# A change to a kernel

A Trainium2 kernel in raw Bass. Each change is traced through the code before it is run; then its result is given, and at the end why.

## The inputs

From the reference program:

~~~python
D_MODEL = 1024
BATCH = 1
SEQ = 1024
DEPTH = 1
ATT_HEADS = 16
ATT_HEAD_DIM = 64
KV_LATENT = 128
IDX_HEADS = 8
IDX_DIM = 64
TOPK_MAX = 256
Q_BLOCK = 128
REL_BUCKETS = 32
REL_MAX_DIST = 128
SSM_INNER = 2 * D_MODEL
SSM_HEAD_DIM = 64
SSM_HEADS = SSM_INNER // SSM_HEAD_DIM
SSM_GROUPS = 4
SSM_HEADS_PER_GROUP = SSM_HEADS // SSM_GROUPS
SSM_STATE = 128
SSM_CONV = 4
SSM_CHUNK = 128
SSM_XBC = SSM_INNER + 2 * SSM_GROUPS * SSM_STATE
FFN_DIM = 2816
FFN_CONV = 3
EPS = 1e-6
IN_SPLITS = (
    ATT_HEADS * ATT_HEAD_DIM,
    KV_LATENT,
    IDX_HEADS * IDX_DIM,
    IDX_DIM,
    IDX_HEADS,
    SSM_INNER,
    SSM_XBC,
    SSM_HEADS,
    D_MODEL,
    D_MODEL,
)
IN_COLS = sum(IN_SPLITS)
MEM_TOKENS = 256
ROPE_THETA = 10000.0
RMS_EPS = 1e-6
NEG_INF = -1e30
MLA_HEADS = 8
Q_LORA = 256
KV_LORA = 128
MLA_NOPE = 64
MLA_ROPE = 32
MLA_QK = MLA_NOPE + MLA_ROPE
MLA_V = 64
MLA_W = MLA_HEADS * MLA_V
DIFF_HEADS = 4
DIFF_D = 32
DIFF_V = 2 * DIFF_D
MEM_HEADS = 4
def setup_inputs(seed=0):
    out = dict(first_inputs(seed))
    for name, value in second_inputs(seed + 1).items():
        if name != "x":
            out[name + "_2"] = value
    return out
def setup_inputs(seed=0):
    import zlib
    import numpy as np
    out = dict(_drawn_inputs(seed))
    spreads = {}
    factors = {'kv_norm': 5.002,
     'conv_ssm_b': 6.474,
     'conv_ffn_b': 7.479,
     'norm_g_2': 8.0,
     'mla_q_norm_g_2': 8.0,
     'mla_kv_norm_g_2': 8.0,
     'mla_qn_g_2': 8.0,
     'mla_kn_g_2': 8.0,
     'diff_qn_g_2': 8.0,
     'diff_kn_g_2': 8.0,
     'diff_lambda_2': 3.97,
     'diff_subln_g_2': 8.0,
     'mem_norm_g_2': 8.0,
     'mem_qn_g_2': 8.0,
     'mem_kn_g_2': 8.0}
    for name, (base, spread) in spreads.items():
        noise = np.random.default_rng([zlib.crc32(name.encode()), seed]).standard_normal(out[name].shape)
        drawn = base * np.exp(spread * noise) if base else spread * noise
        out[name] = __import__('jax').numpy.asarray(drawn.astype(out[name].dtype))
    for name, factor in factors.items():
        out[name] = (out[name] * factor).astype(out[name].dtype)
    return out
~~~

## The kernel

This version passes the check below. Parts that the changes do not touch are left out, as marked.

~~~python
import math
from contextlib import ExitStack
import numpy as np
import concourse.bass as bass
from concourse import mybir
F32 = mybir.dt.float32
BF16 = mybir.dt.bfloat16
I32 = mybir.dt.int32
F32R = mybir.dt.float32r
ALU = mybir.AluOpType
ACT = mybir.ActivationFunctionType
AX = mybir.AxisListType
P = 128
S = 1024
D = 1024
TT = S // P
KT = D // P
EPS = 1e-6
HEADS, HD = 16, 64
# ... lines 20 to 22 left out
INNER = 2048
SSMH = 32
GROUPS = 4
HPG = SSMH // GROUPS
CONV = 4
FFN = 2816
FT = FFN // P
XT = (INNER + 2 * GROUPS * 128) // P
O_Q, O_C, O_QI, O_KI, O_WI, O_Z, O_X, O_DT, O_GA, O_GS = (
# ... lines 32 to 34 left out
MLAH, NOPE, ROPE, MQK = 8, 64, 32, 96
DH, DD = 8, 32
# ... lines 37 to 41 left out
Kf = 1024
# ... lines 43 to 52 left out
def hybrid_two_blocks(nc, t):
    ctx = ExitStack()
    with ctx:
        def sb(name, shape, dt=F32):
            return ctx.enter_context(nc.sbuf_tensor(name, shape, dt))
        def sem(name):
            return ctx.enter_context(nc.semaphore(name))
# ... lines 60 to 62 left out
        def rounded(off):
            if off not in rounded_tiles:
                rounded_tiles[off] = nc.alloc_sbuf_tensor_at(f"rounded{off}", [P, Kf], F32R,
                                                             offset=arena_at + int(off * Kf) * 4)
            return rounded_tiles[off][:, :]
        def at(off, *shape):
            o, n = int(off * Kf), int(np.prod(shape))
            v = arena[:, o:o + n]
            if len(shape) == 2:
                v = v.rearrange("p (a b) -> p a b", b=shape[1])
            if len(shape) == 3:
                v = v.rearrange("p (a b c) -> p a b c", b=shape[1], c=shape[2])
            return v
        ident = sb("ident", [P, P])
        tri = sb("tri", [P, P])
        after = sb("after", [P, P])
# ... lines 79 to 82 left out
        cols = sb("cols", [P, 4, P])
# ... lines 84 to 108 left out
        def dram(name, shape):
            return nc.dram_tensor(name, shape, F32, kind="Internal").ap()
# ... lines 111 to 116 stand in the diff
        psum = ctx.enter_context(nc.psum_tensor("psum", [P, 8, 512], F32))
# ... lines 118 to 122 left out
        tile_of, before = {}, {}
        def bank(name, n=1):
            b = turn[0] if turn[0] + n <= 8 else 0
            turn[0] = (b + n) % 8
            before[name] = owner[b:b + n]
            used[b] += 1
            owner[b:b + n] = [(b, used[b])] * n
            tile_of[name] = (b, used[b], n)
            return psum_of(name)
        def psum_of(name):
            b, _, n = tile_of[name]
            return psum[:, b, :] if n == 1 else psum[:, b:b + n, :].rearrange("p a b -> p (a b)")
        def full(name):
            return filled[tile_of[name][0]]
        def completed(name):
            return filled[tile_of[name][0]], tile_of[name][1]
        def empty(name):
            return evacuated[tile_of[name][0]]
        def written(name):
            return evacuated[tile_of[name][0]], tile_of[name][1] + 1
        def vacated(name, k=0):
            b, count = before[name][k]
            return evacuated[b], count + 1
# ... lines 146 to 151 left out
        spent_by = {}
        def weight(name, pieces, gate=0, split=False):
# ... lines 154 to 166 left out
        def loaded(name):
            i, count = weights[name]
            return wslot_in[i], count
        def weight_at(name, n):
            base = arena[:, (41 + weights[name][0]) * Kf:(42 + weights[name][0]) * Kf]
            return base[:, 0:(Kf // n) * n].rearrange("p (a b) -> p a b", b=n)
        def split(name):
# ... lines 174 to 180 stand in the diff
        w_in2 = kp(t["w_in_2"][0])
        def w_cols(name, w, k0, kn, lo, n, gate=0, split=False):
            weight(name, [(kn, n, 0, n, w[:, k0:k0 + kn, lo:lo + n])], gate, split)
        def w_wide(name, w, kn, lo, n, gate=0, split=False):
            for k in range(0, kn, 2):
                w_cols((name, k), w, k, 2, lo, n, gate, split)
# ... lines 187 to 189 left out
        w_cols("c", w_in, 0, 8, O_C, LAT)
        weight("small", [(8, 40, 0, 8, w_in[:, :, O_WI:O_WI + 8]), (8, 40, 8, 40, w_in[:, :, O_DT:O_DT + 32])])
# ... lines 192 to 212 stand in the diff
            w_cols(("up", j, 1), w_up, 0, 8, FFN + P * j, P, split=True)
# ... lines 214 to 218 left out
        for c, (lo, n) in enumerate(IN2):
# ... lines 220 to 227 left out
        squared = sem("squared")
# ... lines 229 to 232 left out
        relu_used = sem("relu_used")
        exp_ready = sem("exp_ready")
        out_ready = sem("out_ready")
        phase_done = sem("phase_done")
        z_out = [sem(f"z_out{i}") for i in range(4)]
        hT_out = sem("hT_out")
# ... lines 239 to 247 stand in the diff
        step_made = sem("step_made")
# ... lines 249 to 252 left out
        gated = sem("gated")
# ... lines 254 to 261 stand in the diff
        high_made = sem("high_made")
        parts_made = sem("parts_made")
        mem_in = sem("mem_in")
# ... lines 265 to 271 stand in the diff
        w_small_in = sem("w_small_in")
# ... lines 273 to 278 left out
        hT = at(0, KT, S)
        x_tok = at(8, TT, D)
        hs = at(16, 2, D)
        qT = at(8, KT, S)
        attT = qT
# ... lines 284 to 297 left out
        bias_row = at(38.75, 384 // 2 * 2)
# ... lines 299 to 314 stand in the diff
        zc = [at(10 + 2 * n, INNER) for n in range(2)]
# ... lines 316 to 318 left out
        btok = [at(43 + 0.5 * n, 512) for n in range(2)]
# ... lines 320 to 330 stand in the diff
        actT = at(16, FT, S)
        act_parts = [[[rounded(off + n) for n in range(2)] for off in offs]
# ... lines 333 to 353 left out
        squared_n = {}
# ... lines 355 to 379 left out
        sq_order = ([("x", i) for i in range(TT)] + [("ssd", c) for c in range(TT)] + [("h2", i) for i in range(TT)]
                    + [("mem", i) for i in range(2)])
# ... lines 382 to 388 stand in the diff
        def parts(name):
            return parts_made, part_order.index(name) + 1
        def down_step(c, k):
            return c * (FT - 1) + k + 1
# ... lines 393 to 443 left out
        def _(pe):
            def mm(out, lhsT, rhs, start=True, stop=True):
                return pe.matmul(out, lhsT, rhs, start=start, stop=stop)
# ... lines 447 to 455 left out
            def stationary_weights(name, wnames, xT, both=False):
# ... lines 457 to 462 left out
                for half in range(2):
# ... lines 464 to 475 left out
                    if not both:
                        last.then_inc(full((*name, half)), 1)
# ... lines 478 to 489 stand in the diff
                pe.wait_ge(*vacated(name))
                pe.wait_ge(*vacated(name, 1))
                n = 0
                for wn in wnames:
# ... lines 494 to 507 stand in the diff
                ws = [weight_at((name, k), n) for k in range(0, kn, 2)]
                for tt in range(TT):
                    out = bank((*name, tt))
                    pe.wait_ge(*vacated((*name, tt)))
                    for k in range(kn):
                        last = mm(out[:, 0:n], xT[:, k, tt * P:(tt + 1) * P], ws[k // 2][:, k % 2, :],
# ... lines 514 to 520 stand in the diff
                for s in range(n + 4):
                    if s < n:
                        u = units[s]
                        out = bank(("S", base + s), 1 if u["nk"] <= 4 else 2)
                        pe.wait_ge(*vacated(("S", base + s)))
# ... lines 526 to 563 left out
            def norm_tiles(key, src, n0, tiles, before=None):
                for tt in tiles:
                    pe.wait_ge(scaled, n0 + tt + 1)
                    for half in range(2):
                        four((key, tt, half), [src[:, tt % 2, (4 * half + n) * P:(4 * half + n + 1) * P] for n in range(4)])
# ... lines 569 to 578 left out
            for tt in range(TT):
                out = bank(("c", tt))
                pe.wait_ge(*vacated(("c", tt)))
                for k in range(KT):
                    mm(out[:, 0:LAT], hT[:, k, tt * P:(tt + 1) * P], wc[:, k, :], k == 0, k == KT - 1)
# ... lines 584 to 590 stand in the diff
                pe.wait_ge(*written(("qi", j, 1)))
# ... lines 592 to 603 left out
            for wn, key in (("w_uk", "ukT"), ("w_uv", "uvT")):
                pe.wait_ge(*loaded(wn))
# ... lines 606 to 616 stand in the diff
                for half in range(2):
                    out = bank(("kT", j, half))
                    pe.wait_ge(*vacated(("kT", j, half)))
                    mm(out, ukT[:, j * P:(j + 1) * P], ckvT[:, half * 512:half * 512 + 512]).then_inc(full(("kT", j, half)), 1)
# ... lines 621 to 629 left out
            def att_transposed(i):
                pe.wait_ge(*written(("O", HEADS * i + HEADS - 1)))
                for half in range(2):
                    four(("aT", i, half), [att[:, 0, (4 * half + n) * P:(4 * half + n + 1) * P] for n in range(4)])
            attend(units1, 0, att_transposed)
# ... lines 635 to 641 stand in the diff
                here = slice(c * P, (c + 1) * P)
# ... lines 643 to 675 left out
            for n in range(NG + 4):
# ... lines 677 to 689 left out
                if n >= 4 and (n - 4) % GROUPS == 3:
                    cc = (n - 4) // GROUPS
                    pe.wait_ge(ynorm, cc + 1)
                    for q in range(4):
# ... lines 694 to 725 stand in the diff
# ... lines 726 to 732 left out
            def memory():
# ... lines 734 to 740 left out
                for tt in range(2):
                    out = bank(("mem", tt))
                    pe.wait_ge(*vacated(("mem", tt)))
                    for k in range(KT):
# ... lines 745 to 751 stand in the diff
                outs = [bank(("dn", c, tt)) for tt in range(TT)]
                for tt in range(TT):
                    pe.wait_ge(*vacated(("dn", c, tt)))
                for k in range(FT):
# ... lines 756 to 759 left out
                    pe.wait_ge(*parts(("act", c, k)))
                    for tt in range(TT):
                        here = slice(tt * P, (tt + 1) * P)
                        last = three(outs[tt], ah[:, here], al[:, here], wh[:, k % 2, :], wl[:, k % 2, :],
                                     k == 0, k == FT - 1)
# ... lines 765 to 775 stand in the diff
            for tt in range(TT):
                for half in range(2):
                    pe.wait_ge(*written(("h3", tt, half)))
# ... lines 779 to 831 left out
        def _(sp):
# ... lines 833 to 848 left out
            def relative_bias():
# ... lines 850 to 854 left out
                sp.dma_start(biasT, src).then_inc(bias_in, 16)
            def gate_rows():
                sp.wait_ge(phase_done, 4 * 3)
                for c in range(TT):
                    if c >= 2:
# ... lines 860 to 885 stand in the diff
                    sp.dma_start(dst, src).then_inc(wslot_in[slot], 16)
                if n == len(order) - 1:
                    sp.dma_start(xo.rearrange("p a n -> p (a n)"), x3_d).then_inc(back_in[3], 16)
# ... lines 889 to 893 left out
        def _(pool):
# ... lines 895 to 900 left out
            def split_weights(*names):
                for name in names:
                    raw = weight_at(name, P)
                    high_part, low_part = parts_at(name, P)
                    pool.wait_ge(*loaded(name))
                    pool.tensor_copy(high_part, raw)
                    pool.drain()
                    pool.tensor_tensor(out=low_part, in0=raw, in1=high_part.bitcast(F32),
                                       op=ALU.subtract).then_inc(weights_split, 1)
# ... lines 910 to 923 left out
# ... lines 924 to 937 stand in the diff
            for n in range(NG + 4):
# ... lines 939 to 945 left out
                if n >= 6 and (n - 6) % GROUPS == 0:
# ... lines 947 to 954 stand in the diff
            for j in range(FT):
                split_weights(("up", j, 0), ("up", j, 1))
# ... lines 957 to 983 left out
        def _(act):
            def copy(out, name, src=None, func=ACT.Copy, scale=1.0):
                act.wait_ge(*completed(name))
                src = psum_of(name) if src is None else src
                act.activation(out, src, func, scale=scale).then_inc(empty(name), 1)
            def high_part(out, src):
                return act.activation(out, src, ACT.Copy).then_inc(high_made, 1)
            def square_sum(name, src, junk, k=None):
                act.drain()
                ins = act.activation(junk, src, ACT.Square, accum_out=stat_of(name, k))
                return ins
            def scale_tile(name, key, src, buf, tt, first=False):
                if not first and tt >= 2:
                    act.wait_ge(*completed((key, tt - 2, 1)))
                act.wait_ge(*rooted(name))
                r = stat_of(name)
                act.activation(buf[:, tt % 2, :], src, ACT.Copy, scale=r).then_inc(scaled, 1)
# ... lines 1001 to 1022 left out
            for i in range(2, TT):
                for h in range(IDXH):
                    if n >= 2:
                        act.wait_ge(relu_used, n - 1)
# ... lines 1027 to 1040 stand in the diff
                for tt in range(TT):
                    slot = n % 4
                    if n >= 4:
                        act.wait_ge(z_out[slot], 16 * (n // 4))
                    copy(zbuf[:, slot, :], ("z", c, tt), func=ACT.Silu)
# ... lines 1046 to 1060 stand in the diff
                for half in range(2):
                    copy(kT[:, j, half * 512:half * 512 + 512], ("kT", j, half))
            def attend(units, base):
                n = len(units)
                for s in range(n + 3):
# ... lines 1066 to 1075 left out
                    if 0 <= s - 3 and units[s - 3]["ph"] == "a" and units[s - 3]["h"] == HEADS - 1:
                        i = units[s - 3]["i"]
# ... lines 1078 to 1083 stand in the diff
                            act.wait_ge(*completed(("O", g - 3)))
                        pT = rings_of(g)[2][g % 3]
                        for grp in range(last_group(u) + 1):
# ... lines 1087 to 1108 stand in the diff
            for n in range(NG + 4):
# ... lines 1110 to 1127 left out
                if n >= 7 and (n - 7) % GROUPS == 0:
                    cc = (n - 7) // GROUPS
                    for q in range(4):
                        act.wait_ge(*completed(("yt", cc, q)))
                        src = psum_of(("yt", cc, q))
                        for m in range(4):
                            ins = act.activation(yT[:, 4 * q + m, cc * P:(cc + 1) * P], src[:, m * P:(m + 1) * P], ACT.Copy,
                                                 scale=cols[:, 1, 4 * q + m:4 * q + m + 1])
# ... lines 1136 to 1156 stand in the diff
                high_part(h2hi[k], h2T[:, k, :])
            for j in range(FT):
                act.wait_ge(*written(("ug", j)))
# ... lines 1160 to 1176 left out
                        scale_tile(("mem", tt), "mx", memx[:, tt, :], hs3, tt)
# ... lines 1178 to 1262 left out
        def _(dve):
            def tt_(out, a, b, op):
                return dve.tensor_tensor(out=out, in0=a, in1=b, op=op)
            def stt(out, a, scalar, b, op0, op1):
                return dve.scalar_tensor_tensor(out=out, in0=a, scalar=scalar, in1=b, op0=op0, op1=op1)
            def mean(name, n):
                v = stat_of(name)
                dve.tensor_scalar(v, v, 1.0 / n, EPS, ALU.mult, ALU.add).then_inc(mean_ready, 1)
            def heads(ap, n):
                return ap.rearrange("p (h c) -> p h c", h=n)
            def with_gain(key, dst, m, col, tiles):
                for tt in tiles:
                    for half in range(2):
                        dve.wait_ge(*completed((key, tt, half)))
# ... lines 1277 to 1282 stand in the diff
            src = psum_of("cols")
            for m, r in enumerate(COL_ROWS):
                ins = dve.tensor_copy(cols[:, m, 0:r], src[:, m * P:m * P + r])
            ins.then_inc(empty("cols"), 1)
# ... lines 1287 to 1304 left out
            for i in range(2, TT):
                nk = (i + 1) * P
                sc = scores[:, score_off[i]:score_off[i] + nk]
                for h in range(IDXH):
                    dve.wait_ge(*written(("ix", i, h)))
                    w = craw[:, i, LAT + h:LAT + h + 1]
                    if h == 0:
                        dve.tensor_scalar(sc, rel[:, n % 2, 0:nk], w, None, ALU.mult).then_inc(relu_used, 1)
                    else:
                        stt(sc, rel[:, n % 2, 0:nk], w, sc, ALU.mult, ALU.add).then_inc(relu_used, 1)
                    dve.drain()
# ... lines 1316 to 1321 stand in the diff
                with dve.Fori(0, TOPK // 8):
# ... lines 1323 to 1364 left out
            def attend(units, base):
                n = len(units)
                for s in range(n + 3):
# ... lines 1368 to 1381 left out
                    if s >= 3:
# ... lines 1383 to 1400 left out
                        else:
# ... lines 1402 to 1404 left out
                            else:
                                tt_(r, r, lam[:, 4:5], ALU.mult)
                                dve.drain()
                                ins = stt(d, o, r, d, ALU.mult, ALU.add)
                        ins.then_inc(empty(("O", g)), 1)
# ... lines 1410 to 1428 stand in the diff
            tri4 = bc(tri[:, :], GROUPS, 1)
            def ssd_front(c):
                for g in range(GROUPS):
                    dve.wait_ge(*completed(("xt", c, g)))
# ... lines 1433 to 1476 left out
            for n in range(NG + 3):
# ... lines 1478 to 1488 left out
                if n >= 6 and (n - 6) % GROUPS == 0:
                    cc = (n - 6) // GROUPS
                    dve.wait_ge(squared, squared_n[("ssd", cc)])
                    mean(("ssd", cc), INNER // GROUPS)
                    y = heads(yb[cc % 2], GROUPS)
                    dve.wait_ge(*rooted(("ssd", cc)))
# ... lines 1495 to 1510 stand in the diff
                part = x[:, tt, c * 512:(c + 1) * 512]
                dve.wait_ge(*completed((key, c, tt)))
# ... lines 1513 to 1531 stand in the diff
                dve.wait_ge(silu_made, j + 1)
# ... lines 1533 to 1750 left out
~~~

## The check

Each version is built for the chip and then run in the instruction-level simulator with its race detector on. The run must end, and the outputs must be finite and agree with the reference within bounds. A version can fail by a data race, a semaphore race, a deadlock, NaN or inf, wrong values, a read of memory that it has not written, or a refusal by the build. The simulator fills memory that was never written with NaN and refuses most reads of bytes that still belong to an earlier tile. The race detector takes semaphore waits and drains, with what follows from them, as order. Queue order serves between TensorE's matmuls and transposes, except in the row-tile case below; on another engine it does not order a compute instruction's write after an earlier compute instruction's read, whatever the distance. It also counts as data races, when nothing orders them, two engines on one PSUM bank and 32-partition quadrant, reads included; two matmuls from different row tiles of one tiling mode into one bank and quadrant; and two Pool instructions in which different Q7 cores both read or both write the same 16 partitions, the cores being counted from each operand's start partition. A wait on an engine's compute instruction covers its earlier compute instructions. Most reads of SBUF or PSUM bytes last written under another tensor's name are refused, padding included.

## Change 1, to the kernel above

~~~diff
--- before.py
+++ after.py
@@ -111,6 +111,7 @@
         hT_d = dram("hT_d", [P, KT * S])
         attT_d = dram("attT_d", [P, KT * S])
         z_d = dram("z_d", [S, INNER])
+        gate_d = dram("gate_d", [2, KT, P, S])
         bias_d = dram("bias_d", [HEADS, P, 384])
         x1_d = dram("x1_d", [P, TT * D])
         x3_d = dram("x3_d", [P, TT * D])
@@ -174,7 +175,7 @@
             return weights_split, split_order.index(name) + 1
         def parts_at(name, n):
             i = weights[name][0]
-            return [rounded(41 + s).rearrange("p (a b) -> p a b", b=n) for s in (i + 1, i)]
+            return [rounded(41 + s)[:, 0:(Kf // n) * n].rearrange("p (a b) -> p a b", b=n) for s in (i + 1, i)]
         def kp(ap):
             return ap.rearrange("(k p) n -> p k n", p=P)
         w_in = kp(t["w_in"][0])
@@ -192,21 +193,23 @@
         for n in ("w_uk", "w_uv"):
             w_cols(n, t[n][0].rearrange("h d c -> (h d) c").rearrange("(k p) n -> p k n", p=P), 0, 8, 0, LAT)
         for j in range(8):
-            w_cols(("q", j), w_in, 0, 8, O_Q + P * j, P)
+            w_cols(("q", j), w_in, 0, 8, O_Q + P * j, P, split=True)
         for c in range(4):
-            w_wide(("z", c), w_in, 8, O_Z + 512 * c, 512)
+            w_wide(("z", c), w_in, 8, O_Z + 512 * c, 512, split=True)
+        for g, o in enumerate((O_GS, O_GA)):
+            for j in range(KT):
+                w_cols(("gate", g, j), w_in, 0, 8, o + P * j, P, split=True)
         PH_SSM, PH_MERGE, PH_OUT2 = 2, 4, 10
         for j in range(XT):
-            w_cols(("x", j), w_in, 0, 8, O_X + P * j, P, PH_SSM)
+            w_cols(("x", j), w_in, 0, 8, O_X + P * j, P, PH_SSM, True)
         w_so, w_ao, w_o = kp(t["w_ssm_out"][0]), kp(t["w_att_out"][0]), kp(t["w_out"][0])
+        for half in range(2):
+            for j in range(KT):
+                w_cols(("so", half, j), w_so, 8 * half, 8, P * j, P, PH_MERGE, True)
         for j in range(KT):
-            w_cols(("so", j, 0), w_so, 0, 8, P * j, P, PH_MERGE)
-            w_cols(("so", j, 1), w_so, 8, 8, P * j, P, PH_MERGE)
-            w_cols(("gs", j), w_in, 0, 8, O_GS + P * j, P, PH_MERGE)
-            w_cols(("ga", j), w_in, 0, 8, O_GA + P * j, P, PH_MERGE)
-            w_cols(("ao", j), w_ao, 0, 8, P * j, P, PH_MERGE)
+            w_cols(("ao", j), w_ao, 0, 8, P * j, P, PH_MERGE, True)
         for c in range(2):
-            w_wide(("o", c), w_o, 8, 512 * c, 512)
+            w_wide(("o", c), w_o, 8, 512 * c, 512, split=True)
         w_up, w_dn = kp(t["w_ffn_up"][0]), kp(t["w_ffn_down"][0])
         for j in range(FT):
             w_cols(("up", j, 0), w_up, 0, 8, P * j, P, split=True)
@@ -239,9 +242,6 @@
         attT_out = sem("attT_out")
         bias_out = sem("bias_out")
         bias_in = sem("bias_in")
-        conv_ready = sem("conv_ready")
-        conv_used = sem("conv_used")
-        u_used = sem("u_used")
         dt_made = sem("dt_made")
         dt_steps = sem("dt_steps")
         z_in = [sem(f"z_in{i}") for i in range(2)]
@@ -254,8 +254,10 @@
         ynorm = sem("ynorm")
         back_in = [sem(f"back_in{i}") for i in range(6)]
         x_again = sem("x_again")
-        gate_made = sem("gate_made")
+        gate_out = [sem(f"gate_out{i}") for i in range(2)]
+        gate_in = sem("gate_in")
         merged_ready = sem("merged_ready")
+        rows_spent = sem("rows_spent")
         resid = sem("resid")
         x1_out = sem("x1_out")
         silu_made = sem("silu_made")
@@ -265,7 +267,6 @@
         nf_in = sem("nf_in")
         x3_out = sem("x3_out")
         pos_in = sem("pos_in")
-        pads = sem("pads")
         dn_spent = sem("dn_spent")
         angle = sem("angle")
         trig = sem("trig")
@@ -299,16 +300,19 @@
         craw = at(39.5, TT, 168)
         rel = at(16, 2, S)
         kT, v = at(16, KT, S), at(41, TT, D)
-        dtmp = [at(23 + 0.25 * n, TT * SSMH) for n in range(4)]
+        hAhi, hAlo = [[rounded(off + k) for k in range(KT)] for off in (16, 0)]
+        gate_stage = at(37.5, 2, S)
+        dtmp = [at(25 + 0.25 * n, TT * SSMH) for n in range(4)]
         def rings(l_off, p_offs, pt_off):
             return ([at(l_off + n, S) for n in range(2)], [at(q, S) for q in p_offs],
                     [at(pt_off + n, S) for n in range(3)])
         A1 = rings(25, (27, 28, 38.5), 35.5)
         att = at(39.5, 1, D)
-        uB = [at(8 + 1.25 * n, 3 + S) for n in range(2)]
-        accB = [at(11 + n, S) for n in range(2)]
+        hBhi, hBlo = [[rounded(off + k) for k in range(KT)] for off in (8, 0)]
         xsT, bT, cT = at(16, 16, S), at(32, 4, S), at(36, 4, S)
         yT = xsT
+        def xbc_at(j):
+            return xsT[:, j, :] if j < 16 else bT[:, j - 16, :] if j < 20 else cT[:, j - 20, :]
         xdt = [at(0 + 2 * n, INNER) for n in range(2)]
         yb = [at(4 + 2 * n, INNER) for n in range(2)]
         state = at(8, INNER)
@@ -320,11 +324,14 @@
         cbm = [at(44 + 0.5 * n, 512) for n in range(2)]
         yoff = at(45, 512)
         junk = at(45.5, 512)
-        hTd, attTd = at(0, KT, S), at(8, KT, S)
+        yhi, ylo = [[rounded(off + k) for k in range(2 * KT)] for off in (0, 16)]
+        attTd = at(0, KT, S)
+        ahi, alo = [[rounded(off + k) for k in range(KT)] for off in (16, 0)]
         mergedT = at(32, KT, S)
-        gate_s = at(40, S)
-        x1 = at(0, TT, D)
-        hsE, junkE = at(16, 2, D), at(18, D)
+        mhi, mlo = [[rounded(off + k) for k in range(KT)] for off in (24, 32)]
+        gate = at(40, S)
+        x1, x1E = at(0, TT, D), at(16, TT, D)
+        hsE, junkE = at(24, 2, D), at(40, D)
         h2T = at(8, KT, S)
         h2hi, h2lo = [[rounded(off + k) for k in range(KT)] for off in (0, 8)]
         accF = [at(38 + n, S) for n in range(2)]
@@ -382,7 +389,8 @@
         for n in range(TT + 2):
             sq_order += ([("x3", n)] if n < TT else []) + ([("h3", n - 2)] if n >= 2 else [])
         squared_n = {name: n + 1 for n, name in enumerate(sq_order)}
-        part_order = [("h2", k) for k in range(KT)]
+        part_order = [(key, k) for key, n in (("hA", KT), ("hB", KT), ("y", 2 * KT), ("att", KT), ("m", KT), ("h2", KT))
+                      for k in range(n)]
         part_order += [("act", c, k) for c in range(2) for k in range(FT)]
         def high(name):
             return high_made, part_order.index(name) + 1
@@ -478,12 +486,12 @@
                 if both:
                     last.then_inc(full(name), 1)
                 for wn in wnames:
-                    spent_by[wn] = name if both else (*name, 1)
+                    spent_by[wn] = completed(name if both else (*name, 1))
             def three(out, whigh, wlow, xhigh, xlow, first, last):
                 mm(out, whigh, xlow, first, False)
                 mm(out, whigh, xhigh, False, False)
                 return mm(out, wlow, xhigh, False, last)
-            def stationary_parts(name, wnames, xhigh, xlow, key=None):
+            def stationary_parts(name, wnames, xhigh, xlow, key=None, n0=0):
                 for wn in wnames:
                     pe.wait_ge(*split(wn))
                 out2 = bank(name, 2)
@@ -494,14 +502,14 @@
                     wh, wl = parts_at(wn, P)
                     for k in range(8):
                         if key is not None:
-                            pe.wait_ge(*parts((key, n)))
+                            pe.wait_ge(*parts((key, n0 + n)))
                         for lo in (0, 512):
-                            last = three(out2[:, lo:lo + 512], wh[:, k, :], wl[:, k, :], xhigh[n][:, lo:lo + 512],
-                                         xlow[n][:, lo:lo + 512], n == 0, n == 8 * len(wnames) - 1)
+                            last = three(out2[:, lo:lo + 512], wh[:, k, :], wl[:, k, :], xhigh[n0 + n][:, lo:lo + 512],
+                                         xlow[n0 + n][:, lo:lo + 512], n == 0, n == 8 * len(wnames) - 1)
                         n += 1
                 last.then_inc(full(name), 1)
                 for wn in wnames:
-                    spent_by[wn] = name
+                    spent_by[wn] = completed(name)
             def token_rows(name, n, kn, xT):
                 for k in range(0, kn, 2):
                     pe.wait_ge(*loaded((name, k)))
@@ -514,7 +522,30 @@
                                   k == 0, k == kn - 1)
                     last.then_inc(full((*name, tt)), 1)
                 for k in range(0, kn, 2):
-                    spent_by[(name, k)] = (*name, TT - 1)
+                    spent_by[(name, k)] = completed((*name, TT - 1))
+            rows_step = [0]
+            def token_rows_parts(name, n, kn, xhigh, xlow, key=None):
+                outs = [bank((*name, tt)) for tt in range(TT)]
+                for tt in range(TT):
+                    pe.wait_ge(*vacated((*name, tt)))
+                for k in range(kn):
+                    if k % 2 == 0:
+                        pe.wait_ge(*split((name, k)))
+                    wh, wl = parts_at((name, k - k % 2), n)
+                    if key is not None:
+                        pe.wait_ge(*parts((key, k)))
+                    for tt in range(TT):
+                        here = slice(tt * P, (tt + 1) * P)
+                        last = three(outs[tt][:, 0:n], xhigh[k][:, here], xlow[k][:, here], wh[:, k % 2, :], wl[:, k % 2, :],
+                                     k == 0, k == kn - 1)
+                        if k == kn - 1:
+                            last.then_inc(full((*name, tt)), 1)
+                    if k == kn - 1:
+                        spent_by[(name, k - 1)] = completed((*name, TT - 1))
+                    elif k % 2:
+                        last.then_inc(rows_spent, 1)
+                        rows_step[0] += 1
+                        spent_by[(name, k - 1)] = rows_spent, rows_step[0]
             def attend(units, base, after_block):
                 n = len(units)
                 pending = None
@@ -584,7 +615,7 @@
                 for k in range(KT):
                     last = mm(out[:, LAT:LAT + 40], hT[:, k, tt * P:(tt + 1) * P], wsm[:, k, :], k == 0, k == KT - 1)
                 last.then_inc(full(("c", tt)), 1)
-            spent_by["c"] = spent_by["small"] = ("c", TT - 1)
+            spent_by["c"] = spent_by["small"] = completed(("c", TT - 1))
             for half in range(2):
                 pe.wait_ge(*written(("ki", half)))
             for j in range(4):
@@ -606,11 +637,14 @@
                 w = weight_at(wn, P)
                 for half in range(2):
                     four((key, half), [w[:, 4 * half + n, :] for n in range(4)])
-                spent_by[wn] = (key, 1)
+                spent_by[wn] = completed((key, 1))
             for j in range(8):
-                stationary_weights(("q", j), [("q", j)], hT)
+                stationary_parts(("q", j), [("q", j)], hAhi, hAlo, "hA" if j == 0 else None)
             for c in range(4):
-                token_rows(("z", c), 512, 8, hT)
+                token_rows_parts(("z", c), 512, 8, hAhi, hAlo)
+            for g in range(2):
+                for j in range(KT):
+                    stationary_parts(("gate", g, j), [("gate", g, j)], hAhi, hAlo)
             end_phase(pe)
             pe.wait_ge(phase_done, 4 * 1)
             for j in range(8):
@@ -635,7 +669,7 @@
             end_phase(pe)
             pe.wait_ge(phase_done, 4 * 2)
             for j in range(XT):
-                stationary_weights(("xc", j), [("x", j)], hT)
+                stationary_parts(("xc", j), [("x", j)], hBhi, hBlo, "hB" if j == 0 else None)
             end_phase(pe)
             pe.wait_ge(phase_done, 4 * 3)
             def ssd_front(c):
@@ -694,32 +728,16 @@
                         four(("yt", cc, q), [yb[cc % 2][:, (4 * q + m) * P:(4 * q + m + 1) * P] for m in range(4)])
             end_phase(pe)
             pe.wait_ge(phase_done, 4 * 4)
+            for half in range(2):
+                for j in range(KT):
+                    stationary_parts(("so", half, j), [("so", half, j)], yhi, ylo, "y" if j == 0 else None, 8 * half)
             for j in range(KT):
-                stationary_weights(("so", j), [("so", j, 0), ("so", j, 1)], yT, True)
-                if j == 0:
-                    for s in back_in[0:2]:
-                        pe.wait_ge(s, 16)
-                stationary_weights(("gs", j), [("gs", j)], hTd, True)
-                stationary_weights(("ga", j), [("ga", j)], hTd, True)
-                stationary_weights(("ao", j), [("ao", j)], attTd, True)
+                stationary_parts(("ao", j), [("ao", j)], ahi, alo, "att" if j == 0 else None)
             end_phase(pe)
             pe.wait_ge(phase_done, 4 * 5)
-            pe.wait_ge(merged_ready, KT)
-            token_rows(("o", 0), 512, 8, mergedT)
-            for k in range(0, 8, 2):
-                pe.wait_ge(*loaded((("o", 1), k)))
-            ws = [weight_at((("o", 1), k), 512) for k in range(0, 8, 2)]
-            for tt in range(TT + 2):
-                if tt < TT:
-                    out = bank(("o", 1, tt))
-                    pe.wait_ge(*vacated(("o", 1, tt)))
-                    for k in range(KT):
-                        last = mm(out, mergedT[:, k, tt * P:(tt + 1) * P], ws[k // 2][:, k % 2, :], k == 0, k == KT - 1)
-                    last.then_inc(full(("o", 1, tt)), 1)
-                if tt >= 2:
-                    norm_tiles("h2", hsE, TT, [tt - 2])
-            for k in range(0, 8, 2):
-                spent_by[(("o", 1), k)] = ("o", 1, TT - 1)
+            for c in range(2):
+                token_rows_parts(("o", c), 512, 8, mhi, mlo, "m" if c == 0 else None)
+            norm_tiles("h2", hsE, TT, range(TT))
             for tt in range(TT):
                 for half in range(2):
                     pe.wait_ge(*written(("h2", tt, half)))
@@ -745,7 +763,7 @@
                         last = mm(out, memT[:, k, tt * P:(tt + 1) * P], ws[k // 2][:, k % 2, :], k == 0, k == KT - 1)
                     last.then_inc(full(("mem", tt)), 1)
                 for k in range(0, 8, 2):
-                    spent_by[("mem", k)] = ("mem", 1)
+                    spent_by[("mem", k)] = completed(("mem", 1))
                 pe.wait_ge(sq_ready, 1)
                 four(("kmT",), [memkv[:, n % 2, (n // 2) * P:(n // 2 + 1) * P] for n in range(4)])
             for c in range(2):
@@ -765,11 +783,11 @@
                         if k == FT - 1:
                             last.then_inc(full(("dn", c, tt)), 1)
                     if k == FT - 1:
-                        spent_by[(("dn", c), k - 1)] = ("dn", c, TT - 1)
+                        spent_by[(("dn", c), k - 1)] = completed(("dn", c, TT - 1))
                     else:
                         last.then_inc(dn_spent, 1)
                         if k % 2:
-                            spent_by[(("dn", c), k - 1)] = down_step(c, k)
+                            spent_by[(("dn", c), k - 1)] = dn_spent, down_step(c, k)
                 if c == 0:
                     memory()
             norm_tiles("h3", hs3, 2 * TT + 2, range(TT))
@@ -860,26 +878,25 @@
                         sp.wait_ge(gated, c - 1)
                     sp.dma_start(zc[c % 2], z_d[c * P:(c + 1) * P, :]).then_inc(z_in[c % 2], 16)
             def branch_inputs():
-                sp.dma_start(hTd.rearrange("p k s -> p (k s)"), hT_d).then_inc(back_in[0], 16)
+                sp.wait_ge(*completed(("so", 0, KT - 1)))
                 sp.dma_start(attTd.rearrange("p k s -> p (k s)"), attT_d).then_inc(back_in[1], 16)
+            def tokens_again():
+                sp.wait_ge(phase_done, 4 * 1)
+                sp.dma_start(hT.rearrange("p k s -> p (k s)"), hT_d).then_inc(back_in[0], 16)
             def residual():
-                sp.wait_ge(phase_done, 4 * 5)
-                sp.dma_start(x1, t["x"][0].rearrange("(a p) n -> p a n", p=P)).then_inc(x_again, 16)
+                sp.wait_ge(*completed(("ao", KT - 1)))
+                sp.dma_start(x1E, t["x"][0].rearrange("(a p) n -> p a n", p=P)).then_inc(x_again, 16)
             def mla_weights():
                 sp.wait_ge(phase_done, 4 * 8)
                 sp.dma_start(wuq, kp(t["w_uq_2"][0])).then_inc(w_small_in, 16)
                 sp.dma_start(wukv, t["w_ukv_2"][0]).then_inc(w_small_in, 16)
-            ahead = {"w_uk": relative_bias, ("so", 0, 0): gate_rows, ("gs", 0): branch_inputs,
-                     ("up", 0, 0): residual, (("o2", 0), 0): mla_weights}
+            ahead = {"w_uk": relative_bias, ("x", 0): tokens_again, ("so", 0, 0): gate_rows,
+                     ("so", 1, 4): branch_inputs, (("o", 1), 0): residual, (("o2", 0), 0): mla_weights}
             for n, (name, slot, earlier, pieces, gate) in enumerate(order):
                 if name in ahead:
                     ahead[name]()
                 for tile in earlier:
-                    last = spent_by[tile]
-                    if isinstance(last, int):
-                        sp.wait_ge(dn_spent, last)
-                    else:
-                        sp.wait_ge(*completed(last))
+                    sp.wait_ge(*spent_by[tile])
                 if gate:
                     sp.wait_ge(phase_done, 4 * gate)
                 for dst, src in pieces:
@@ -924,14 +941,14 @@
             pool.drain()
             pool.sem_inc(consts_made, 1)
             power(*[("x", i) for i in range(TT)], "ckv")
+            split_weights(*[("q", j) for j in range(8)])
+            split_weights(*[(("z", c), k) for c in range(4) for k in range(0, 8, 2)])
+            split_weights(*[("gate", g, j) for g in range(2) for j in range(KT)])
             end_phase(pool)
             pool.wait_ge(phase_done, 4 * 1)
             end_phase(pool)
             pool.wait_ge(phase_done, 4 * 2)
-            for u in uB:
-                pool.memset(u[:, 0:CONV - 1], 0.0)
-            pool.drain()
-            pool.sem_inc(pads, 1)
+            split_weights(*[("x", j) for j in range(XT)])
             end_phase(pool)
             pool.wait_ge(phase_done, 4 * 3)
             NG = TT * GROUPS
@@ -947,8 +964,11 @@
                     power(("ssd", (n - 6) // GROUPS))
             end_phase(pool)
             pool.wait_ge(phase_done, 4 * 4)
+            split_weights(*[("so", half, j) for half in range(2) for j in range(KT)])
+            split_weights(*[("ao", j) for j in range(KT)])
             end_phase(pool)
             pool.wait_ge(phase_done, 4 * 5)
+            split_weights(*[(("o", c), k) for c in range(2) for k in range(0, 8, 2)])
             power(*[("h2", i) for i in range(TT)])
             end_phase(pool)
             pool.wait_ge(phase_done, 4 * 6)
@@ -1027,14 +1047,16 @@
                     nk = (i + 1) * P
                     copy(rel[:, n % 2, 0:nk], ("ix", i, h), psum_of(("ix", i, h))[:, 0:nk], ACT.Relu)
                     n += 1
+            act.wait_ge(relu_used, n)
+            for k in range(KT):
+                high_part(hAhi[k], hT[:, k, :])
             for half in range(2):
                 copy(ckvT[:, half * 512:half * 512 + 512], ("ckvT", half), scale=cols[:, 1, 43:44])
             for key, dst in (("ukT", ukT), ("uvT", uvT)):
                 for half in range(2):
                     copy(dst[:, half * 512:half * 512 + 512], (key, half))
             for j in range(8):
-                for half in range(2):
-                    copy(qT[:, j, half * 512:half * 512 + 512], ("q", j, half), scale=-HD ** -0.5)
+                copy(qT[:, j, :], ("q", j), scale=-HD ** -0.5)
             act.wait_ge(bias_out, 16)
             n = 0
             for c in range(4):
@@ -1046,15 +1068,23 @@
                     act.wait_ge(*written(("z", c, tt)))
                     act.dma_start(z_d[tt * P:(tt + 1) * P, c * 512:(c + 1) * 512], zbuf[:, slot, :]).then_inc(z_out[slot], 16)
                     n += 1
+            for s in z_out:
+                act.wait_ge(s, 16 * 8)
+            for n in range(2 * KT):
+                g, j, slot = n // KT, n % KT, n % 2
+                if n >= 2:
+                    act.wait_ge(gate_out[slot], 16 * (n // 2))
+                copy(gate_stage[:, slot, :], ("gate", g, j), func=ACT.Sigmoid)
+                act.wait_ge(*written(("gate", g, j)))
+                act.dma_start(gate_d[g, j], gate_stage[:, slot, :]).then_inc(gate_out[slot], 16)
             act.wait_ge(dt_steps, 1)
             act.activation(dtmp[1], dtmp[0], ACT.Exp, scale=-1.0)
             act.wait_ge(rows_in, 16 * len(ROWS))
             act.activation(r_alog, r_alog, ACT.Exp).then_inc(dt_steps, 1)
             act.wait_ge(dt_steps, 3)
             act.activation(dtmp[0], dtmp[2], ACT.Ln).then_inc(dt_steps, 1)
-            for s in z_out:
-                act.wait_ge(s, 16 * 8)
-            act.wait_ge(hT_out, 16)
+            for s in gate_out:
+                act.wait_ge(s, 16 * KT)
             end_phase(act)
             act.wait_ge(phase_done, 4 * 1)
             for j in range(8):
@@ -1078,6 +1108,9 @@
                         for half in range(2):
                             copy(attT[:, 4 * half:4 * half + 4, i * P:(i + 1) * P], ("aT", i, half),
                                  psum_of(("aT", i, half)).rearrange("p (a b) -> p a b", b=P))
+                        act.wait_ge(*written(("aT", i, 1)))
+                        act.dma_start(attT_d.rearrange("p (k s) -> p k s", k=KT)[:, :, i * P:(i + 1) * P],
+                                      attT[:, :, i * P:(i + 1) * P]).then_inc(attT_out, 16)
                     if 0 <= s - 1 < n:
                         u, g = units[s - 1], base + s - 1
                         if s - 1 >= 3:
@@ -1087,22 +1120,15 @@
                             w = min(4, u["nk"] - 4 * grp) * P
                             copy(pT[:, grp * 512:grp * 512 + w], ("T", g, grp), psum_of(("T", g, grp))[:, 0:w])
             attend(units1, 0)
-            act.wait_ge(*written(("aT", TT - 1, 1)))
-            act.dma_start(attT_d, attT.rearrange("p k s -> p (k s)")).then_inc(attT_out, 16)
-            act.wait_ge(attT_out, 16)
+            act.wait_ge(attT_out, 16 * TT)
             end_phase(act)
             act.wait_ge(phase_done, 4 * 2)
-            for j in range(XT + 1):
-                if j < XT:
-                    if j >= 2:
-                        act.wait_ge(conv_ready, j - 1)
-                    for half in range(2):
-                        lo = CONV - 1 + half * 512
-                        copy(uB[j % 2][:, lo:lo + 512], ("xc", j, half))
-                if j >= 1:
-                    act.wait_ge(conv_ready, j)
-                    dst = xsT[:, j - 1, :] if j <= 16 else bT[:, j - 17, :] if j <= 20 else cT[:, j - 21, :]
-                    act.activation(dst, accB[(j - 1) % 2], ACT.Silu).then_inc(conv_used, 1)
+            act.wait_ge(back_in[0], 16)
+            for k in range(KT):
+                high_part(hBhi[k], hT[:, k, :])
+            for j in range(XT):
+                act.wait_ge(*written(("xc", j)))
+                act.activation(xbc_at(j), xbc_at(j), ACT.Silu)
             end_phase(act)
             act.wait_ge(phase_done, 4 * 3)
             NG = TT * GROUPS
@@ -1136,21 +1162,33 @@
                         ins.then_inc(empty(("yt", cc, q)), 1)
             end_phase(act)
             act.wait_ge(phase_done, 4 * 4)
+            def gate_again(n):
+                act.dma_start(gate, gate_d[n // KT, n % KT]).then_inc(gate_in, 16)
+            gate_again(0)
+            for k in range(2 * KT):
+                high_part(yhi[k], yT[:, k, :])
             for j in range(KT):
-                if j >= 1:
-                    act.wait_ge(merged_ready, j)
-                copy(gate_s, ("gs", j), func=ACT.Sigmoid)
-                copy(mergedT[:, j, :], ("ga", j), func=ACT.Sigmoid)
+                copy(mergedT[:, j, :], ("so", 0, j))
+            for n in range(1, 2 * KT + 1):
+                act.wait_ge(merged_ready, n)
+                if n < 2 * KT:
+                    gate_again(n)
+                if n in (4, 5):
+                    act.wait_ge(back_in[1], 16)
+                    for k in range(4 * (n - 4), 4 * (n - 4) + 4):
+                        high_part(ahi[k], attTd[:, k, :])
+                if n > KT:
+                    high_part(mhi[n - KT - 1], mergedT[:, n - KT - 1, :])
             end_phase(act)
             act.wait_ge(phase_done, 4 * 5)
             for n in range(TT + 1):
                 if n < TT:
                     act.wait_ge(*written(("o", 1, n)))
-                    square_sum(("h2", n), x1[:, n, :], junkE).then_inc(squared, 1)
+                    square_sum(("h2", n), x1E[:, n, :], junkE).then_inc(squared, 1)
+                    act.dma_start(x1_d[:, n * D:(n + 1) * D], x1E[:, n, :]).then_inc(x1_out, 16)
                 if n >= 1:
-                    scale_tile(("h2", n - 1), "h2", x1[:, n - 1, :], hsE, n - 1)
-            act.dma_start(x1_d, x1.rearrange("p a n -> p (a n)")).then_inc(x1_out, 16)
-            act.wait_ge(x1_out, 16)
+                    scale_tile(("h2", n - 1), "h2", x1E[:, n - 1, :], hsE, n - 1)
+            act.wait_ge(x1_out, 16 * TT)
             end_phase(act)
             act.wait_ge(phase_done, 4 * 6)
             for k in range(KT):
@@ -1277,6 +1315,9 @@
                         src = psum_of((key, tt, half)).rearrange("p (a b) -> p a b", b=P)
                         g = cols[:, m, col + 4 * half:col + 4 * half + 4]
                         tt_(dst[:, 4 * half:4 * half + 4, tt * P:(tt + 1) * P], src, bc(g, P), ALU.mult).then_inc(empty((key, tt, half)), 1)
+            def low_part(name, out, src, high_part):
+                dve.wait_ge(*high(name))
+                return tt_(out, src, high_part.bitcast(F32), ALU.subtract).then_inc(parts_made, 1)
             for b in range(8):
                 dve.sem_inc(evacuated[b], 1)
             dve.wait_ge(*completed("cols"))
@@ -1316,6 +1357,9 @@
                     n += 1
                 tt_(sc[:, nk - P:nk], sc[:, nk - P:nk], future, ALU.add)
                 dve.drain()
+            dve.wait_ge(hT_out, 16)
+            for k in range(KT):
+                low_part(("hA", k), hAlo[k], hT[:, k, :], hAhi[k])
             for i in range(2, TT):
                 nk = (i + 1) * P
                 sc = scores[:, score_off[i]:score_off[i] + nk]
@@ -1410,19 +1454,18 @@
             attend(units1, 0)
             end_phase(dve)
             dve.wait_ge(phase_done, 4 * 2)
-            dve.wait_ge(pads, 1)
+            for k in range(KT):
+                low_part(("hB", k), hBlo[k], hT[:, k, :], hBhi[k])
             for j in range(XT):
-                dve.wait_ge(*written(("xc", j, 0)))
-                dve.wait_ge(*written(("xc", j, 1)))
-                if j >= 2:
-                    dve.wait_ge(conv_used, j - 1)
-                a, u = accB[j % 2], uB[j % 2]
-                dve.tensor_scalar(a, u[:, 3:3 + S], cols[:, 0, 3 * XT + j:3 * XT + j + 1],
+                dve.wait_ge(*completed(("xc", j)))
+                a, u = xbc_at(j), psum_of(("xc", j))
+                dve.tensor_scalar(a, u, cols[:, 0, 3 * XT + j:3 * XT + j + 1],
                                   cols[:, 0, CONV * XT + j:CONV * XT + j + 1], ALU.mult, ALU.add)
                 for m in (2, 1, 0):
                     dve.drain()
-                    ins = stt(a, u[:, m:m + S], cols[:, 0, m * XT + j:m * XT + j + 1], a, ALU.mult, ALU.add)
-                ins.then_inc(conv_ready, 1)
+                    ins = stt(a[:, 3 - m:S], u[:, 0:S - 3 + m], cols[:, 0, m * XT + j:m * XT + j + 1], a[:, 3 - m:S],
+                              ALU.mult, ALU.add)
+                ins.then_inc(empty(("xc", j)), 1)
             end_phase(dve)
             dve.wait_ge(phase_done, 4 * 3)
             NG = TT * GROUPS
@@ -1495,16 +1538,29 @@
                     tt_(y, y, bc(stat_of(("ssd", cc)), 512), ALU.mult).then_inc(ynorm, 1)
             end_phase(dve)
             dve.wait_ge(phase_done, 4 * 4)
+            for k in range(2 * KT):
+                low_part(("y", k), ylo[k], yT[:, k, :], yhi[k])
             for j in range(KT):
-                dve.wait_ge(*written(("gs", j)))
-                dve.wait_ge(*completed(("so", j)))
-                tt_(gate_s, gate_s, psum_of(("so", j)), ALU.mult).then_inc(empty(("so", j)), 1)
-                dve.wait_ge(*written(("ga", j)))
                 m = mergedT[:, j, :]
-                dve.wait_ge(*completed(("ao", j)))
-                tt_(m, m, psum_of(("ao", j)), ALU.mult).then_inc(empty(("ao", j)), 1)
+                dve.wait_ge(*written(("so", 0, j)))
+                dve.wait_ge(*completed(("so", 1, j)))
+                tt_(m, m, psum_of(("so", 1, j)), ALU.add).then_inc(empty(("so", 1, j)), 1)
                 dve.drain()
-                tt_(m, m, gate_s, ALU.add).then_inc(merged_ready, 1)
+                dve.wait_ge(gate_in, 16 * (j + 1))
+                tt_(m, m, gate, ALU.mult).then_inc(merged_ready, 1)
+                if j in (4, 5):
+                    for k in range(4 * (j - 4), 4 * (j - 4) + 4):
+                        low_part(("att", k), alo[k], attTd[:, k, :], ahi[k])
+            for j in range(KT + 1):
+                if j < KT:
+                    m = mergedT[:, j, :]
+                    dve.wait_ge(gate_in, 16 * (KT + j + 1))
+                    dve.wait_ge(*completed(("ao", j)))
+                    tt_(gate, gate, psum_of(("ao", j)), ALU.mult).then_inc(empty(("ao", j)), 1)
+                    dve.drain()
+                    tt_(m, m, gate, ALU.add).then_inc(merged_ready, 1)
+                if j >= 1:
+                    low_part(("m", j - 1), mlo[j - 1], mergedT[:, j - 1, :], mhi[j - 1])
             end_phase(dve)
             dve.wait_ge(phase_done, 4 * 5)
             def add_to(x, key, c, tt):
@@ -1513,19 +1569,17 @@
                 tt_(part, part, psum_of((key, c, tt)), ALU.add).then_inc(empty((key, c, tt)), 1)
             dve.wait_ge(x_again, 16)
             for tt in range(TT):
-                add_to(x1, "o", 0, tt)
-            for n in range(TT + 2):
+                add_to(x1E, "o", 0, tt)
+            for n in range(TT + 5):
                 if n < TT:
-                    add_to(x1, "o", 1, n)
-                    dve.wait_ge(squared, squared_n[("h2", n)])
-                    mean(("h2", n), D)
-                if n >= 2:
-                    with_gain("h2", h2T, 1, 16, [n - 2])
+                    add_to(x1E, "o", 1, n)
+                if 1 <= n <= TT:
+                    dve.wait_ge(squared, squared_n[("h2", n - 1)])
+                    mean(("h2", n - 1), D)
+                if n >= 5:
+                    with_gain("h2", h2T, 1, 16, [n - 5])
             end_phase(dve)
             dve.wait_ge(phase_done, 4 * 6)
-            def low_part(name, out, src, high_part):
-                dve.wait_ge(*high(name))
-                return tt_(out, src, high_part.bitcast(F32), ALU.subtract).then_inc(parts_made, 1)
             for k in range(KT):
                 low_part(("h2", k), h2lo[k], h2T[:, k, :], h2hi[k])
             def gate_times_value(j):
~~~

### Trace

**Step 1. Hunks.**
- DRAM: new `gate_d` [2, 8, 128, 1024].
- `parts_at`: slices to `(Kf // n) * n`, which is 1024 for n = 128 and 512.
- Weights: q, z, gate, x, so, ao and o become split; so is reordered by half.
- Semaphores: `conv_ready`, `conv_used`, `u_used`, `gate_made`, `pads` go; `gate_out`, `gate_in`, `rows_spent` come.
- Arena (units of Kf): hAhi 16–24, hAlo 0–8, gate_stage 37.5–39.5, dtmp 25–26, hBhi 8–16, hBlo 0–8, yhi 0–16, ylo 16–32, ahi 16–24, alo 0–8, mhi 24–32, mlo 32–40, gate 40, x1E 16–24, hsE 24–26, junkE 40.
- `part_order` gains hA, hB, y, att, m; `spent_by` holds (semaphore, value).
- PE: `n0`, `token_rows_parts`, part matmuls for q, z, gate, xc, so, ao, o; h2 norm moved after both o passes.
- SP: `tokens_again`, new waits in `branch_inputs` and `residual`.
- Pool: more `split_weights`; pad memset removed.
- ACT: hA highs, gate stores, per-block attT stores, hB highs, Silu in place, merge loop, per-tile x1 stores.
- DVE: `low_part` moved up, lows added, convolution from PSUM, merge loops, lagged h2 loop.

**Step 2. hA parts.** ACT waits `relu_used >= n`, so every DVE read of `rel` (16–18) is done before hAhi is written. DVE overwrites hT in place with hAlo after `hT_out >= 16` and `high(("hA", k))`. PE's last plain reads of hT are the c, ki and qi matmuls. The "ix" tiles follow them in PE order, and DVE waits `written(("ix", i, h))`, which closes that hazard. The wait `act.wait_ge(hT_out, 16)` is replaced by the DVE one, and DVE ends the phase afterwards. Both counters run hA 1–8, hB 9–16, y 17–32, att 33–40, m 41–48, h2 49–56, and both engines issue in that order.

**Step 3. Tensor names.** `tokens_again` writes 0–8 under the arena name after `phase_done >= 4`. ACT reads hT after `back_in[0]`, and DVE reads it after the high, so the names agree. Whether phase-1 attention uses 0–8 is in lines left out; the old code kept hT there until xc, so the region was reserved. hBhi overwrites attT after `attT_out >= 128`. `mergedT[:, j]` is read by the high part and then replaced by mlo, which PE reads under that name. attTd is DMA-written, then replaced by alo. x1E is written by DMA before its reads. Who first touches xdt, yb and state in phase 3 is left out.

**Step 4. z pass.** `token_rows_parts` takes all 8 banks. `rows_spent` increments at k = 1, 3, 5; at k = 7 only `full` increments, so no instruction carries two. Each bank holds one group with `start` only on the first matmul at k = 0. Pool splits q, z, gate in the weight order. The slot logic of `weight` is left out.

**Step 5. gate_stage and dtmp.** gate_stage spans 37.5–39.5 and covers `bias_row` (38.75). ACT waits `bias_out >= 16` earlier and `z_out >= 128` just before, which protects bias_row's store and any zbuf overlap. Slot waits: n = 2 waits gate_out[0] ≥ 16, n = 15 waits gate_out[1] ≥ 112, the end waits 128 each; one DMA is in flight per semaphore. Other tenants of 37.5–39.5 and of 25–26 are left out. The layout lines that would decide this are not printed.

**Step 6. Convolution.** Old tap m read `u[:, m:m+S]` with a pad of 3, so out[t] uses x[t+m−3]. The new `a[:, 3-m:S]` against `u[:, 0:S-3+m]` pairs a[t] with u[t−3+m]; m = 2 gives lengths 1023 and 1023. Each op has one PSUM tensor input. A drain precedes each tap. ACT waits `written(("xc", j))` and only then applies Silu. xsT 16–40 does not meet hB at 0–16.

**Step 7. so halves.** ylo overwrites yT in place after each high. so,0 reads parts 0–7 (yhi 0–8, ylo 16–24); so,1 reads 8–15 with `n0 = 8`. `branch_inputs` waits `completed(("so", 0, 7))` before writing 0–8. ACT writes ahi 16–24 after `back_in[1]`, which follows from that wait. DVE's lows of 16–24 precede PE's parts waits. This closes.

**Step 8. `gate` ring.** DVE j waits `gate_in >= 16(j+1)`, reads, increments `merged_ready`; ACT waits `merged_ready >= n` before reloading. In the second loop j = 0 waits 144, reached by `gate_again(8)` after `merged_ready >= 8`. The last reader of `gate` carries the increment. The product is (so0+so1)·σ(gs) + σ(ga)·ao, with g = 0 being O_GS, which matches the old formula. At n = 4 ACT needs `back_in[1]`, issued before weight (so,1,4) and needing only so,0,7. At j = 4 DVE needs highs att 0–3, made at n = 4 after `merged_ready >= 4`; no cycle forms.

**Step 9. mhi over ylo.** mhi[0] at 24 overwrites ylo[8], read by so,1,7. ACT waits `merged_ready >= 9`, and DVE had waited `completed(("so", 1, 7))` before that. DVE's `low_part(("m", j-1))` overwrites mergedT after ACT's high, which itself waited for DVE's add. Ordered.

**Step 10. residual.** x1E overwrites ahi after `completed(("ao", 7))`. That wait follows the parts of att, hence DVE's reads of ahi. The o,0 weights precede it in SP order and o,1 follows; o,1 is needed only in phase 5.

**Step 11. hsE over mhi.** hsE 24–26 overwrites mhi[0..1]. `scale_tile` for tile 0 runs at n = 1, after `written(("o", 1, 1))`. That covers PE up to k = 7, tt = 1, and mhi[0], mhi[1] are last read at k = 0, 1, so the hazard closes. junkE at 40 is free after phase 4.

**Step 12. h2 loop, deadlock?** Pool first splits all eight o weights, then runs `power`; the splits need no h2 result. PE's h2 tiles reuse banks in turn: (0,0) and (0,1) take the banks of o,1,0 and o,1,1; tile 3 takes those of o,1,6 and o,1,7; tile 4 takes those of h2,0.
- DVE n = 5: add 5, waits squared 4, then `with_gain` 0. ACT squares 4 at its n = 4, after scale 2, which needs PE h2,0,1 (banks freed at DVE n = 0, 1) and rooted 2.
- ACT n = 5: square 5, scale 4 needs h2,2 (banks of o,1,4 and o,1,5, freed at DVE n = 5).
- DVE n = 6 needs squared 5, already made. ACT n = 6: square 6, scale 5 needs h2,3,1 and so add 7. DVE n = 7 does add 7 first, then waits squared 6, made before scale 5.
- DVE n = 8 waits squared 7, which ACT issues after scale 5 and `written(o,1,7)`; satisfied. Scale 6 needs h2,4, freed by `with_gain` 0; scale 7 needs h2,5 and mean 7.

The loop ends. h2T 8–16 meets no live tile.

**Step 13. Per-block DMAs.** `attT_out` and `x1_out` are waited only at 128, the full count. The x1E store follows `written(("o", 1, n))`, and x1E is not rewritten in the phase. The attT store waits on ACT's own copy. Whether later attention reads of qT touch other column blocks matters not, as DMA and PE both read.

**Step 14. Accuracy.** The three-term product drops only low×low, a form already used for the up projection.

**Step 15. Forecast.** No fault follows from the printed lines. The riskiest new access is the DMA into attTd over yhi 0–8 with ahi over ylo 16–24, closed by `sp.wait_ge(*completed(("so", 0, KT - 1)))`. The remaining risk lies in the unprinted layout around gate_stage, dtmp and hAhi, and in the weight slots. A pass is expected.

Verdict before the run: it passes the check (chance of passing: 62 in 100).

### Result

The version passed the check.

## Why change 1 passed

A near version deadlocked:

~~~text
DeadlockException: Deadlock detected!
simulate(): machine quiescent with 28 timeline(s) still parked — deadlock:
  core 0 I-16546: parked on SemWait { wait: SyncWait { sync_type: semaphore, id: 106, ant_name: Some("filled6"), wait_mode: sem_ge_imm, wait_value: Some(120), wait_reg: None }, receive_overhead_ns: 0 }
  core 0 I-17293: parked on SemWait { wait: SyncWait { sync_type: semaphore, id: 137, ant_name: Some("mean_ready"), wait_mode: sem_ge_imm, wait_value: Some(23), wait_reg: None }, receive_overhead_ns: 35 }
[cut]
~~~

From that version to this one:

~~~diff
--- before.py
+++ after.py
@@ -1571,11 +1571,12 @@
             for tt in range(TT):
                 add_to(x1E, "o", 0, tt)
-            for n in range(TT + 2):
+            for n in range(TT + 5):
                 if n < TT:
                     add_to(x1E, "o", 1, n)
-                    dve.wait_ge(squared, squared_n[("h2", n)])
-                    mean(("h2", n), D)
-                if n >= 2:
-                    with_gain("h2", h2T, 1, 16, [n - 2])
+                if 1 <= n <= TT:
+                    dve.wait_ge(squared, squared_n[("h2", n - 1)])
+                    mean(("h2", n - 1), D)
+                if n >= 5:
+                    with_gain("h2", h2T, 1, 16, [n - 5])
             end_phase(dve)
             dve.wait_ge(phase_done, 4 * 6)
~~~

The rule comes from the code: a `bank` tile waits for its previous owner's evacuation, so every DVE evacuation must be issued before any DVE wait that depends on it. PE now runs `norm_tiles("h2", hsE, TT, range(TT))` after o,1 holds all eight banks, so h2 tile t (t ≤ 3) needs `add_to(x1E, "o", 1, 2t)` and 2t+1.

In the near loop, `with_gain("h2", h2T, 1, 16, [n - 2])` at n = 4 waits for `completed(("h2", 2, 1))`. That tile takes the bank of o,1,5, which DVE frees only at n = 5. Pool's `power` calls name 8 x tiles, "ckv" and 8 ssd chunks before the h2 tiles. At one `mean_ready` count each, 17 + 5 = 22 are made by then, and the wait for 23 in the message is the one for h2 tile 5, whose mean DVE issues only at n = 5. The message names neither the engine nor the tile of the `filled6` wait, and it does not fit that h2 tile: the two-bank tiles so and ao leave `turn` even, so o,1,5 sits in an odd bank. ACT stands at `written(("o", 1, 5))`, a wait on `evacuated`.

Here `if n >= 5` holds every `with_gain` back. Tile 0 is drained at n = 5, tile 3 at n = 8, after add 7. Waiting on `squared_n[("h2", n - 1)]` is not needed to break the cycle: square 6 follows ACT's scale 4, which needs add 5, and square 7 follows scale 5, which needs add 7; DVE issues each add before the wait of the same n.

On a chip. No chip run of this version is shown, and a pass in the simulator leaves that open.

The trace in hindsight. Step 12 decided it: it mapped h2 tiles onto the o,1 banks and ran DVE n = 5 to 8 against ACT.

One false statement there: "ACT n = 5: square 5, scale 4" followed by squared 6 "made before scale 5" is right, but "banks of o,1,4 and o,1,5, freed at DVE n = 5" holds only for o,1,5; o,1,4 is freed at n = 4. Step 6 gave xsT as 16–40; xsT is 16–32, and bT and cT fill 32–40, which leaves its conclusion standing.

Steps 3, 4 and 5 rested on left-out lines: phase-1 use of 0–8, the slot logic of `weight`, other tenants of 37.5–39.5 and 25–26. The pass settles these for the simulator. Step 15 named the attTd load as riskiest; the near run shows the h2 loop was the tight spot.

To carry over. When a matmul pass is changed to hold all eight PSUM banks and later tiles reuse them in turn, map each later tile to the evacuation that frees its bank. Then check that the evacuating engine issues that evacuation before any wait that depends on the later tile.
